# A change to a kernel

A Trainium2 kernel in Tile. Each change is traced through the code before it is run; then its result is given, and at the end why.

## The inputs

From the reference program:

~~~python
D_MODEL = 1024
BATCH = 1
SEQ = 512
DEPTH = 1
N_META = 16
BLOCK_Q = 128
EPS = 1e-6
NEG_INF = -1e30
SSM_WIDTH = D_MODEL // 2
SSM_GROUP = 16
SSM_GROUPS = SSM_WIDTH // SSM_GROUP
SSM_STATE = 64
DT_MIN = 1e-3
DT_MAX = 1e-1
ATT_HEADS = 4
QK_DIM = 64
V_DIM = 2 * QK_DIM
ATT_WIDTH = ATT_HEADS * V_DIM
QK_COLS = ATT_HEADS * 2 * QK_DIM
IN_COLS = SSM_WIDTH + 2 * QK_COLS + ATT_WIDTH + 2 * D_MODEL
SPLITS = (SSM_WIDTH,
          SSM_WIDTH + QK_COLS,
          SSM_WIDTH + 2 * QK_COLS,
          SSM_WIDTH + 2 * QK_COLS + ATT_WIDTH,
          SSM_WIDTH + 2 * QK_COLS + ATT_WIDTH + D_MODEL)
D_FF = ((8 * D_MODEL // 3 + 127) // 128) * 128
CONV_W = 3
DEPTH_2 = 2
CHUNK = 64
D_MIX = D_MODEL
GROUP_W = D_MIX // 4
NORM_EPS = 1e-6
MASK_VALUE = -1e30
GATE_FLOOR = 1e-20
A_KERNEL = 31
B_HEADS = 4
B_DK = GROUP_W // B_HEADS
B_DV = GROUP_W // B_HEADS
C_HEADS = 4
C_HEADDIM = GROUP_W // C_HEADS
C_GROUPS = 2
C_STATE = 128
C_CONV = 4
D_HEADS = 4
D_Q_RANK = 256
def setup_inputs(seed=0):
    out = dict(first_inputs(seed))
    for name, value in second_inputs(seed + 1).items():
        if name != "x":
            out[name + "_2"] = value
    return out
def setup_inputs(seed=0):
    import zlib
    import numpy as np
    out = dict(_drawn_inputs(seed))
    spreads = {}
    factors = {'ssm_a_re': 8.0,
     'ssm_a_im': 2.803,
     'ssm_log_dt': 2.808,
     'ssm_b_re': 3.942,
     'ssm_b_im': 3.935,
     'ssm_c_re': 3.981,
     'ssm_c_im': 3.941,
     'ssm_glu_b': 8.0,
     'q_norm_g': 4.218,
     'k_norm_g': 4.335,
     'subln_g': 3.981,
     'conv_b': 6.959,
     'post_norm_g_2': 3.042,
     'a_dw_b_2': 4.817,
     'a_ln_g_2': 8.0,
     'a_ln_b_2': 8.0,
     'a_pw_b_2': 5.95,
     'b_norm_g_2': 6.365,
     'c_norm_g_2': 3.848,
     'd_qa_g_2': 8.0,
     'd_kva_g_2': 8.0}
    for name, (base, spread) in spreads.items():
        noise = np.random.default_rng([zlib.crc32(name.encode()), seed]).standard_normal(out[name].shape)
        drawn = base * np.exp(spread * noise) if base else spread * noise
        out[name] = jnp.asarray(drawn.astype(out[name].dtype))
    for name, factor in factors.items():
        out[name] = (out[name] * factor).astype(out[name].dtype)
    return out
~~~

## The kernel

This version passes the check below. Parts that the changes do not touch are left out, as marked.

~~~python
from contextlib import ExitStack
import numpy as np
import concourse.bass as bass
import concourse.tile as tile
from concourse import mybir
F32 = mybir.dt.float32
F32R = mybir.dt.float32r
I32 = mybir.dt.int32
AF = mybir.ActivationFunctionType
ALU = mybir.AluOpType
AX = mybir.AxisListType
T = 528
HT = 264
NM = 16
S = 512
GW = 1024
# ... lines 17 to 23 stand in the diff
def rev(x):
    return reversed(list(enumerate(x)))
class Layout:
    def __init__(self):
        self.off = {}
        self.n = 0
    def add(self, name, w):
        self.off[name] = (self.n, w)
        self.n += w
def _cols(v):
    v = np.asarray(v)
    return np.ascontiguousarray(v.reshape(-1, 128).T)
def vec_parts(d):
    parts = []
    def put(name, a):
        a = np.asarray(a, np.float32)
        parts.append((name, a.reshape(128, -1)))
    put("n1g", _cols(d["norm1_g"][0]))
    put("n2g", _cols(d["norm2_g"][0]))
    put("qg", np.tile(d["q_norm_g"][0], 2))
    put("kg", np.tile(d["k_norm_g"][0], 2))
    put("slg", d["subln_g"][0])
    put("glub", _cols(d["ssm_glu_b"][0]))
    put("cw", np.stack([_cols(d["conv_w"][0][k]) for k in range(3)], 1))
# ... lines 48 to 53 left out
    dd = d["ssm_d"][0].reshape(16, 32).T
# ... lines 55 to 87 left out
def big_consts():
    q = np.arange(128)[:, None]
    c = np.arange(T)[None, :]
# ... lines 91 to 93 left out
def const_parts():
# ... lines 95 to 99 left out
    qm = np.arange(128)[:, None]
    km = np.arange(16)[None, :]
    dm = (qm - km).astype(np.float32)
    put("distm", np.where(dm >= 0, dm, np.float32(2.56e32)))
# ... lines 104 to 106 left out
    dm = np.zeros((128, 2, 16))
    for p in range(32):
        dm[p, p // 16, p % 16] = 1.0
    put("dmask", dm)
# ... lines 111 to 129 left out
OFF2 = dict(a_val=0, a_glu=256, a_gate=512, b_q=768, b_f=1024, b_i=1280, b_gate=1536, c_xbc=1792, c_dt=2560,
# ... lines 131 to 136 left out
def blk(W, ks, c0, c1):
    n = c1 - c0
    w = W[ks[0] * 128:(ks[-1] + 1) * 128, c0:c1]
    return w.reshape(len(ks), 128, n).transpose(1, 0, 2).reshape(128, len(ks) * n)
# ... lines 141 to 143 left out
def weight_order():
# ... lines 145 to 157 left out
    for n in range(8):
        o.append(("wo", n))
# ... lines 160 to 164 left out
    for l in range(2):
# ... lines 166 to 168 left out
        f("b_f", 2), f("b_q", 2), f("kvm", 2), f("d_cq", 2), f("b_i", 2)
# ... lines 170 to 176 left out
        for n in range(8):
            o.append(("out2t" if l else "out2", (l, n)))
    return o
def pack_weights(d, order):
    gs = []
    k8 = list(range(8))
    for kind, i in order:
        if kind == "u":
            g = blk(d["w_in"][0], [2 * i, 2 * i + 1], 0, 512)
        elif kind == "in":
            g = blk(d["w_in"][0], k8, i * 128, i * 128 + 128)
        elif kind == "glu":
            g = blk(d["ssm_glu_w"][0], [0, 1, 2, 3], i * 256, i * 256 + 256)
        elif kind == "so":
            g = np.concatenate([blk(d["w_ssm_out"][0], [0, 1, 2, 3], i * 128, i * 128 + 128),
                                blk(d["w_att_out"][0], [0, 1, 2, 3], i * 128, i * 128 + 128)], 1)
        elif kind == "wo":
            g = blk(d["w_o"][0], k8, i * 128, i * 128 + 128)
        elif kind == "up":
            g = blk(d["w_up"][0], k8, i * 128, i * 128 + 128)
        elif kind == "dn":
            a, b, n = i
            g = blk(d["w_down"][0], list(range(a, b)), n * 128, n * 128 + 128)
        elif kind == "in2":
# ... lines 201 to 213 left out
        elif kind == "sm":
# ... lines 215 to 226 left out
        elif kind == "pw":
            g = blk(d["a_pw_w_2"][i], [0, 1], 0, 256)
        elif kind == "out2":
            l, n = i
            g = blk(d["w_out_2"][l], k8, n * 128, n * 128 + 128)
        elif kind == "out2t":
# ... lines 233 to 240 left out
def pack(d):
# ... lines 242 to 245 left out
    xT = np.ascontiguousarray(h.T.reshape(8, 128, T))
# ... lines 247 to 262 left out
class Build:
# ... lines 264 to 267 left out
    def __init__(self, ctx, tc, ap, dbg=None):
# ... lines 269 to 272 left out
        self.vl, self.cl = layouts()
        ec = ctx.enter_context
        self.cp = ec(tc.tile_pool(name="cp", bufs=1))
        self.up = ec(tc.tile_pool(name="up", bufs=1))
        self.wp = ec(tc.tile_pool(name="wp", bufs=4))
        self.sp = ec(tc.tile_pool(name="sp", bufs=4))
        self.dp = ec(tc.tile_pool(name="dp", bufs=1, space=bass.MemoryType.DRAM))
        self.pp = ec(tc.tile_pool(name="pp", bufs=1, space=bass.MemoryType.PSUM))
        self.free_units = list(range(self.NU))
        self.owner = {}
        self.nid = 0
        self.worder = weight_order()
        self.wq = []
        self.tasks = []
        self.wnext = 0
    def chain(self):
        first = []
        def mm(**kw):
            i = self.nc.tensor.matmul(**kw)
            if first:
                self.tc.keep_in_program_order(i)
            first.append(i)
        return mm
    def uid(self, s):
        self.nid += 1
        return f"{s}{self.nid}"
    def unit(self, dt=F32, nm="u"):
        if not self.free_units:
            import collections, re
            print('UNITS', collections.Counter(re.sub(r'\d+$', '', x[2]) for x in self.owner.values()))
        i = self.free_units.pop(0)
        t = self.up.tile([128, T], dt, tag=f"u{i}", name=self.uid(nm))
        self.owner[id(t)] = (i, t, nm)
        return t
    def free(self, *ts):
        for t in ts:
            i = self.owner.pop(id(t))[0]
            self.free_units.append(i)
    def psum(self, tag, bufs):
        return self.pp.tile([128, 512], F32, tag=tag, name=self.uid(tag), bufs=bufs)
    def pj(self):
        return self.psum("pj", 3)
    def sA(self):
        return self.psum("sA", 2)
    def sB(self):
        return self.psum("sB", 2)
    def so(self):
        return self.psum("so", 1)
    def small(self, w, dt=F32, tag=None, bufs=None):
        kw = {} if bufs is None else {"bufs": bufs}
        return self.sp.tile([128, w], dt, tag=tag or f"s{w}", name=self.uid("s"), **kw)
    def const(self, shape, nm, dt=F32):
        return self.cp.tile(shape, dt, tag=nm, name=nm)
    def v(self, name, a=0, b=None):
        o, w = self.vl.off[name]
        return self.vec[:, o + a:o + (w if b is None else b)]
    def c(self, name, a=0, b=None):
        o, w = self.cl.off[name]
        return self.cst[:, o + a:o + (w if b is None else b)]
# ... lines 332 to 340 left out
    def pump(self):
        for g in list(self.tasks):
            if next(g, self) is self:
                self.tasks.remove(g)
    def drain(self):
        while self.tasks:
            self.pump()
    def _fetch(self, ahead=HP):
        nc = self.nc
        i = self.wnext
        self.wnext += 1
        kind, a = self.worder[i]
        n = GW
        if kind == "dn":
            n = (a[1] - a[0]) * 128
        elif kind == "pw" or kind == "sm" and a[1] == 0:
            n = 512
        with self.tc.high_priority(offset=ahead):
            raw = self.wp.tile([128, GW], F32, tag="wr", name=self.uid("wr"), bufs=3)
            h = self.wp.tile([128, GW], F32R, tag="wh", name=self.uid("wh"))
            l = self.wp.tile([128, GW], F32R, tag="wl", name=self.uid("wl"))
            cs = [slice(0, n)] if i else [slice(0, 512), slice(512, GW)]
            for c in cs:
                nc.sync.dma_start(out=raw[:, c], in_=self.ap["wst"][i, :, c])
            eng = nc.gpsimd if self.lpool(i, kind, a) else nc.vector
            for c in cs:
                nc.scalar.activation(out=h[:, c], in_=raw[:, c], func=AF.Copy)
                eng.tensor_tensor(out=l[:, c], in0=raw[:, c], in1=h.bitcast(F32)[:, c], op=ALU.subtract)
        self.wq.append((self.worder[i], h, l))
# ... lines 370 to 380 stand in the diff
        k, h, l = self.wq.pop(0)
        assert k == key, (k, key)
        return h, l
    def mm3(self, out, wh, wl, w0, M, nk, xs, sl, kstep=128, mid=False):
        mm = self.nc.tensor.matmul
        for k in range(nk):
            if mid and k == nk // 2:
                self.pump()
            a = wh[:, w0 + k * kstep:w0 + k * kstep + M]
            b = wl[:, w0 + k * kstep:w0 + k * kstep + M]
            xh, xl = xs[k]
            mm(out=out, lhsT=a, rhs=xh[:, sl], start=k == 0, stop=False)
            mm(out=out, lhsT=a, rhs=xl[:, sl], start=False, stop=False)
            mm(out=out, lhsT=b, rhs=xh[:, sl], start=False, stop=k == nk - 1)
    def projh(self, w, w0, nk, xs, kstep=128, halves=H1, mid=False):
        for sl in halves:
            if mid and sl.start > NM:
                self.tick()
            p = self.pj()[:, :sl.stop - sl.start]
            self.mm3(p, w[0], w[1], w0, 128, nk, xs, sl, kstep)
            yield sl, p
    def split(self, src, n0=0, n1=T):
        nc = self.nc
        xh = self.unit(F32R, "xh")
        xl = self.unit(F32R, "xl")
        nc.scalar.activation(out=xh[:, n0:n1], in_=src, func=AF.Copy)
        nc.vector.tensor_tensor(out=xl[:, n0:n1], in0=src, in1=xh.bitcast(F32)[:, n0:n1], op=ALU.subtract)
        return xh, xl
    def split_scale(self, src, scale, xh, xl):
        self.nc.scalar.activation(out=xh, in_=src, func=AF.Copy, scale=scale)
# ... lines 411 to 419 left out
    def rsq(self, ss, scale, eps, w, add=None):
        V = self.nc.vector
        P = ss.shape[0]
        m, y, t, h = (self.small(w, tag=f"rq{w}", bufs=8)[:P] for _ in range(4))
        if add is None:
# ... lines 425 to 428 left out
        V.tensor_scalar(out=ti, in0=m.bitcast(I32), scalar1=1, scalar2=None, op0=ALU.arith_shift_right)
        V.tensor_scalar(out=yi, in0=ti, scalar1=-1.0, scalar2=float(0x5f3759df), op0=ALU.mult, op1=ALU.add)
        V.tensor_scalar(out=h, in0=m, scalar1=-0.5, scalar2=None, op0=ALU.mult)
# ... lines 432 to 438 left out
    def ns_add(self, st, n, src, hs, eng):
        nc = self.nc
        if n == 0:
            nc.scalar.activation(out=st["A"][:, hs], in_=src, func=AF.Square)
        else:
            s = self.unit()
            nc.scalar.activation(out=s[:, hs], in_=src, func=AF.Square)
# ... lines 446 to 471 left out
    def split_g(self, xn, n, x, g, hs):
        xh, xl = xn[n]
# ... lines 474 to 503 left out
    def u_stage(self):
        nc = self.nc
        V = nc.vector
        mm = nc.tensor.matmul
        g = self.v("n1g")
        full = slice(0, T)
# ... lines 510 to 516 left out
        ws = [self.weights(("u", j)) for j in range(4)]
        self.tc.keep_in_program_order(nc.sync.dma_start(out=self.u_lam[:, :256], in_=self.ap["s5p"][:, 1024:1280]))
        self.tc.keep_in_program_order(nc.sync.dma_start(out=self.dist, in_=self.ap["big"]))
        for k in range(8):
# ... lines 521 to 526 left out
            for (n, hf), p in zip(tiles, ps):
                sl = slice(hf * HT, hf * HT + HT)
                c = slice((k % 2) * 512 + n * 128, (k % 2) * 512 + n * 128 + 128)
                h, lo = ws[k // 2][0][:, c], ws[k // 2][1][:, c]
# ... lines 531 to 544 left out
        for (n, hf), p in zip(tiles, ps):
# ... lines 546 to 549 left out
        self.xn = xg
        return U
    def range_red(self, y, k, x, shift, sp=None):
        V = self.nc.vector
# ... lines 554 to 558 left out
        if sp is None:
# ... lines 560 to 562 left out
        V.tensor_scalar(out=k, in0=k, scalar1=MAG, scalar2=None, op0=ALU.add)
        V.tensor_scalar(out=k, in0=k, scalar1=-MAG, scalar2=None, op0=ALU.add)
        V.scalar_tensor_tensor(out=y, in0=k, scalar=-C1, in1=x, op0=ALU.mult, op1=ALU.add)
        V.scalar_tensor_tensor(out=y, in0=k, scalar=-C2, in1=y, op0=ALU.mult, op1=ALU.add)
        V.scalar_tensor_tensor(out=y, in0=k, scalar=-C3, in1=y, op0=ALU.mult, op1=ALU.add)
        if sp is None:
# ... lines 569 to 571 left out
        V.tensor_scalar(out=y, in0=y, scalar1=3.1415925, scalar2=-3.1415925, op0=ALU.min, op1=ALU.max)
# ... lines 573 to 585 left out
        V = nc.vector
# ... lines 587 to 605 left out
        V.tensor_mul(out=ar, in0=are, in1=dt)
        V.tensor_mul(out=th, in0=aim, in1=dt)
# ... lines 608 to 620 left out
        V.tensor_mul(out=L[:, 1], in0=cs, in1=mag.unsqueeze(1).to_broadcast([128, 2, 16]))
# ... lines 622 to 624 left out
        V.tensor_mul(out=ta, in0=L[:, 2], in1=L[:, 1])
        V.tensor_sub(out=L[:, 3, 0], in0=ta[:, 0], in1=ta[:, 1])
        V.tensor_mul(out=tb[:, 0], in0=L[:, 2, 0], in1=L[:, 1, 1])
        V.tensor_mul(out=tb[:, 1], in0=L[:, 2, 1], in1=L[:, 1, 0])
        V.tensor_add(out=L[:, 3, 1], in0=tb[:, 0], in1=tb[:, 1])
# ... lines 630 to 632 left out
        V.tensor_mul(out=r4, in0=mag, in1=mag)
        V.tensor_mul(out=r4, in0=r4, in1=r4)
# ... lines 635 to 644 left out
        V.tensor_mul(out=t1, in0=are, in1=are)
        V.tensor_mul(out=t2, in0=aim, in1=aim)
        V.tensor_add(out=den, in0=t1, in1=t2)
        V.reciprocal(out=den, in_=den)
        V.tensor_scalar(out=nre, in0=LR[:, 1], scalar1=-1.0, scalar2=None, op0=ALU.add)
        V.tensor_mul(out=t1, in0=nre, in1=are)
        V.tensor_mul(out=t2, in0=LI[:, 1], in1=aim)
        V.tensor_add(out=t1, in0=t1, in1=t2)
        V.tensor_mul(out=fr, in0=t1, in1=den)
        V.tensor_mul(out=t1, in0=LI[:, 1], in1=are)
        V.tensor_mul(out=t2, in0=nre, in1=aim)
        V.tensor_sub(out=t1, in0=t1, in1=t2)
        V.tensor_mul(out=fi, in0=t1, in1=den)
# ... lines 658 to 670 left out
        V.tensor_mul(out=w1, in0=br, in1=frb)
        V.tensor_mul(out=w2, in0=bi, in1=fib)
        V.tensor_sub(out=bbr, in0=w1, in1=w2)
        V.tensor_mul(out=w1, in0=bi, in1=frb)
        V.tensor_mul(out=w2, in0=br, in1=fib)
        V.tensor_add(out=bbi, in0=w1, in1=w2)
# ... lines 677 to 682 left out
        V.tensor_tensor(out=dmv, in0=self.c("dmask").unsqueeze(1).to_broadcast([128, 16, 32]),
                        in1=self.v("sd").unsqueeze(2).to_broadcast([128, 16, 32]), op=ALU.mult)
# ... lines 685 to 693 left out
    def s5_prep(self, q):
        nc = self.nc
        V, G = nc.vector, nc.gpsimd
# ... lines 697 to 704 left out
        nc.scalar.activation(out=ct[:, :, :32], in_=ca, func=AF.Copy)
        nc.scalar.activation(out=stt[:, :, :32], in_=sa, func=AF.Copy)
# ... lines 707 to 719 left out
        def outer(dst, j0, br, bi, neg):
# ... lines 721 to 724 left out
            for t, (x1, x2, op) in zip(dst, (((lr, b_r), (li, b_i), 0), ((lr, b_i), (li, b_r), 1))):
# ... lines 726 to 744 left out
        for src in (Pr, Pi):
# ... lines 746 to 749 left out
            nc.scalar.activation(out=t[:, :512], in_=p, func=AF.Copy)
# ... lines 751 to 759 left out
        V.tensor_tensor(out=Ks, in0=p[:, :128], in1=self.dmv[:, pr].rearrange("p a c -> p (a c)"), op=ALU.add)
# ... lines 761 to 782 left out
    def s5_main(self, q, U, st):
        nc = self.nc
        V, G = nc.vector, nc.gpsimd
# ... lines 786 to 814 left out
        V.tensor_tensor(out=w(m[0], 0), in0=w(Zr, 0), in1=w(CT, 0), op=ALU.mult)
        G.tensor_tensor(out=w(m[1], 0), in0=w(Zi, 0), in1=w(ST, 0), op=ALU.mult)
        V.tensor_tensor(out=w(Zr, 0), in0=w(Zr, 0), in1=w(ST, 0), op=ALU.mult)
        G.tensor_tensor(out=w(Zi, 0), in0=w(Zi, 0), in1=w(CT, 0), op=ALU.mult)
        Sr, Si = CT, ST
        V.tensor_tensor(out=w(Sr, 1), in0=w(m[0], 0), in1=w(m[1], 0), op=ALU.subtract)
        V.tensor_tensor(out=w(Si, 1), in0=w(Zr, 0), in1=w(Zi, 0), op=ALU.add)
# ... lines 822 to 828 left out
        for a in range(2):
            p = self.sA()
            for kk in range(2):
# ... lines 832 to 834 left out
                ws = slice(k * 128, k * 128 + 128)
                nc.tensor.matmul(out=o, lhsT=st["Tz"][:, ws], rhs=U[:, cs], start=True, stop=False)
                nc.tensor.matmul(out=o, lhsT=st["Or"][:, ws], rhs=Sr[:, cs], start=False, stop=False)
                nc.tensor.matmul(out=o, lhsT=st["Oi"][:, ws], rhs=Si[:, cs], start=False, stop=True)
            nc.scalar.activation(out=ys[:, a * HT:a * HT + HT], in_=p[:, :HT], func=AF.Copy)
# ... lines 840 to 855 left out
    def s5_proj(self, w, w0, xs, kstep):
        for hf in range(2):
            p = self.pj()[:, :2 * (T // 4 - 2)]
# ... lines 859 to 861 left out
        xs = []
        for k in range(4):
            y = self.ycs[k]
            with self.tc.issue_after(self.last):
                self.nc.scalar.activation(out=y, in_=y, func=AF.Gelu_apprx_tanh)
            xs.append(self.split(y))
        self.hb = self.const([128, 4], "s_hb")
        self.nc.vector.tensor_scalar(out=self.hb, in0=self.v("glub"), scalar1=0.5, scalar2=None, op0=ALU.mult)
        return xs
    def glu(self, n, w, xs):
        t = self.unit()
        for hf, p in self.s5_proj(w, (n % 2) * 128, xs, 256):
            self.nc.scalar.activation(out=self.ph(t)[:, 2 * hf:2 * hf + 2], in_=p.rearrange("p (j c) -> p j c", j=2), func=AF.Tanh,
                                      bias=self.hb[:, n:n + 1], scale=0.5)
        self.nc.vector.scalar_tensor_tensor(out=self.ph(t), in0=self.ph(t), scalar=1.0, in1=self.ph(self.ycs[n]), op0=ALU.add, op1=ALU.mult)
        xh, xl = self.unit(F32R, "xh"), self.unit(F32R, "xl")
        tv, hv, lv = (self.ph(x) for x in (t, xh, xl))
        self.nc.scalar.activation(out=hv, in_=tv, func=AF.Copy, scale=0.5)
        self.nc.vector.scalar_tensor_tensor(out=lv, in0=tv, scalar=0.5, in1=hv.bitcast(F32), op0=ALU.mult, op1=ALU.subtract)
        self.free(t, self.ycs[n])
        return xh, xl
    def evac(self, f, w, hs):
        for sl, p in self.projh(w, 0, 8, self.xn, halves=hs, mid=True):
            self.nc.vector.tensor_tensor(out=f[:, sl], in0=p, in1=self.r[:, sl], op=ALU.mult)
# ... lines 886 to 902 stand in the diff
        yield
        dst[i] = p
    def k_parts(self, f):
        nc = self.nc
        ks = []
        for j in range(2):
            a, b = (slice(o * 64, o * 64 + 64) for o in (j, 1 - j))
            t = self.unit(F32R, "ks")
            nc.scalar.activation(out=t[a], in_=f[a], func=AF.Copy)
            nc.gpsimd.tensor_tensor(out=t[b], in0=f[a], in1=t[a].bitcast(F32), op=ALU.subtract)
            ks.append(t)
        return ks
    def q_parts(self, f):
        nc = self.nc
        qs = []
        lo = self.unit(F32R, "ql")
        for j in range(2):
            a, b = (slice(o * 64, o * 64 + 64) for o in (j, 1 - j))
            t = self.unit(F32R, "qq")
            nc.scalar.activation(out=t[a, :S], in_=f[a, NM:], func=AF.Copy)
            nc.scalar.activation(out=t[b, :S], in_=f[a, NM:], func=AF.Copy)
            nc.gpsimd.tensor_tensor(out=lo[a, :S], in0=f[a, NM:], in1=t[a, :S].bitcast(F32), op=ALU.subtract)
            qs.append(t)
# ... lines 926 to 928 left out
        V = nc.vector
# ... lines 930 to 932 left out
        V.tensor_tensor(out=t, in0=lv[:, :, 0], in1=lv[:, :, 1], op=ALU.mult)
        e = self.const([128, 2], "le")
        V.tensor_reduce(out=e, in_=t, axis=AX.X, op=ALU.add)
        nc.scalar.activation(out=e, in_=e, func=AF.Exp)
        self.nlam = self.const([128, 1], "nlam")
        V.tensor_sub(out=self.nlam, in0=e[:, 1:2], in1=e[:, 0:1])
        V.tensor_scalar(out=self.nlam, in0=self.nlam, scalar1=-0.2, scalar2=None, op0=ALU.add)
# ... lines 940 to 944 left out
        V.tensor_scalar(out=self.qg, in0=self.v("qg"), scalar1=0.125, scalar2=None, op0=ALU.mult)
        self.slg = self.const([128, 1], "slgs")
        V.tensor_scalar(out=self.slg, in0=self.v("slg"), scalar1=1.0 - 0.2, scalar2=None, op0=ALU.mult)
    def v_fill(self, w, i):
        f = self.unit()
        self.evac(f, w, H1)
        self.spawn(self.v_tokens(f, i))
    def v_tokens(self, f, i):
# ... lines 953 to 957 left out
        nc.scalar.activation(out=vt[:, :512], in_=pt, func=AF.Copy)
# ... lines 959 to 963 left out
    def attention_meta(self):
        nc = self.nc
        V = nc.vector
        yield
        pp = [self.sB() for _ in range(2)]
        for h in range(4):
            for j in range(2):
                sl = slice(j * 64, j * 64 + 64)
                nc.tensor.matmul(out=pp[j][:16, h * 16:h * 16 + 16], lhsT=self.qm[sl, h], rhs=self.km[sl, h],
# ... lines 973 to 979 left out
        V.tensor_reduce(out=mx, in_=s3, axis=AX.X, op=ALU.max)
        V.tensor_tensor(out=s3, in0=s3, in1=mx.unsqueeze(2).to_broadcast([16, 8, 16]), op=ALU.subtract)
        nc.scalar.activation(out=s[:16, :128], in_=s[:16, :128], func=AF.Exp)
        V.tensor_reduce(out=mx, in_=s3, axis=AX.X, op=ALU.add)
        V.reciprocal(out=mx, in_=mx)
        m2 = mx.rearrange("p (h j) -> p h j", j=2)
        V.tensor_scalar(out=m2[:, :, 1], in0=m2[:, :, 1], scalar1=self.nlam[:16], scalar2=None, op0=ALU.mult)
        V.tensor_tensor(out=s3, in0=s3, in1=mx.unsqueeze(2).to_broadcast([16, 8, 16]), op=ALU.mult)
        w = s[:16, 128:192].rearrange("p (h k) -> p h k", h=4)
        V.tensor_tensor(out=w, in0=s4[:, :, 0], in1=s4[:, :, 1], op=ALU.add)
# ... lines 990 to 993 left out
        V.tensor_copy(out=s[:16, 192:256], in_=pt[:16, :64])
# ... lines 995 to 1001 left out
        nc.scalar.activation(out=sq[:16, :512], in_=po[:16], func=AF.Square)
        V.tensor_reduce(out=ss, in_=sq[:16, :512].rearrange("p (h d) -> p h d", h=4), axis=AX.X, op=ALU.add)
        r = self.rsq(ss, 1.0 / 128, EPS, 4)
        V.tensor_tensor(out=sq[:16, :512].rearrange("p (h d) -> p h d", h=4), in0=po[:16].rearrange("p (h d) -> p h d", h=4),
                        in1=r.unsqueeze(2).to_broadcast([16, 4, 128]), op=ALU.mult)
# ... lines 1007 to 1011 left out
        V.tensor_copy(out=self.om, in_=pt[:, :64])
# ... lines 1013 to 1015 left out
    def meta_out(self, h):
        xh, xl = self.yatt[h]
        self.split_scale(self.om[:, h * 16:h * 16 + 16], self.slg, xh[:, :NM], xl[:, :NM])
    def attention_head(self, h, qs, ks):
        nc = self.nc
        V = nc.vector
        while qs[h] is None or ks[h] is None or self.vts[h] is None or (h and h - 1 not in self.heads_scored):
            yield
        q, k, vt = qs[h], ks[h], self.vts[h]
# ... lines 1025 to 1031 left out
        def scores(i):
# ... lines 1033 to 1039 left out
            for n, c in enumerate(cs):
# ... lines 1041 to 1046 left out
                for j in range(2):
                    m = mx[:, 8 + j:9 + j] if n else mc[j]
                    V.tensor_tensor_reduce(out=pj[i, j][:, c], in0=p[j][:, :c.stop - c.start],
                                           in1=bias[:, T - W + c.start:T - W + c.stop], scale=-1.0,
# ... lines 1051 to 1062 left out
        def weights(i):
# ... lines 1064 to 1070 left out
            nc.scalar.activation(out=wt[:, :(i + 1) * 128], in_=pt[:, :(i + 1) * 128], func=AF.Copy)
# ... lines 1072 to 1096 left out
        s = self.unit()
        ss = self.small(8, tag="ass", bufs=2)
        nc.scalar.activation(out=s[:, :S], in_=po, func=AF.Square)
        V.tensor_reduce(out=ss[:, :4], in_=s[:, :S].rearrange("p (i d) -> p i d", i=4), axis=AX.X, op=ALU.add)
        V.tensor_tensor(out=ss[:, 4:], in0=sm[:, :4], in1=sm[:, :4], op=ALU.mult)
        V.tensor_scalar(out=ss[:, 4:], in0=ss[:, 4:], scalar1=EPS, scalar2=None, op0=ALU.mult)
        r = self.rsq(ss[:, :4], 1.0 / 128, None, 4, add=ss[:, 4:])
        V.tensor_tensor(out=s[:, :S].rearrange("p (i d) -> p i d", i=4), in0=po.rearrange("p (i d) -> p i d", i=4),
                        in1=r.unsqueeze(2).to_broadcast([128, 4, 128]), op=ALU.mult)
        yield
        yield
        pt = self.sB()
        self.transposes(pt, lambda j: s[:, j * 128:j * 128 + 128])
        self.yatt[h] = xh, xl = self.unit(F32R, "xh"), self.unit(F32R, "xl")
        self.split_scale(pt, self.slg, xh[:, NM:], xl[:, NM:])
        self.free(s)
        self.heads_done.append(h)
        if self.om is not None:
            self.meta_out(h)
    def block1(self):
        nc = self.nc
        V, G = nc.vector, nc.gpsimd
        self.setup()
        U = self.u_stage()
# ... lines 1121 to 1126 stand in the diff
        self.yatt = [None] * 4
        s5 = [self.s5_task(q, U[q]) for q in range(4)]
        next(s5[0])
        self.spawn(s5[0])
        self.step = 0
        def tick():
            self.step += 1
            if self.step in self.S5_STARTS:
                self.spawn(s5[self.S5_STARTS.index(self.step) + 1])
            self.pump()
        self.tick = tick
        for n in range(4):
            self.qk_fill(self.weights(("in", 8 + n)), self.v("kg"), ks, self.km, n)
            tick()
            self.qk_fill(self.weights(("in", 4 + n)), self.qg, qs, self.qm, n)
            tick()
            self.v_fill(self.weights(("in", 12 + n)), n)
            self.spawn(self.attention_head(n, qs, ks))
            tick()
        self.spawn(self.attention_meta())
        gates = []
        def gate_fill(n):
            t = self.unit(F32, "gs")
            self.evac(t, self.weights(("in", 16 + n)), HG)
            self.last = nc.scalar.activation(out=t[:, T0:], in_=t[:, T0:], func=AF.Tanh, scale=0.5).ins
            gates.append(t)
            tick()
        for n in range(self.GLU_AT):
            gate_fill(n)
        self.free(self.u_bb, self.u_c, *self.u_s5, *self.cta)
        xs = self.glu_in()
        for n in range(self.GLU_AT, self.GLU_AT + 2):
            gate_fill(n)
        yssm = []
        for n in range(4):
            if n % 2 == 0:
                w = self.weights(("glu", n // 2))
            yssm.append(self.glu(n, w, xs))
            if n % 2:
                tick()
        for x in xs:
            self.free(*x)
        for n in range(self.GLU_AT + 2, 16):
            gate_fill(n)
        for x in self.xn:
            self.free(*x)
        self.drain()
        self.free(self.r, self.dist, self.vm)
        self.hT = [self.unit(F32, "hT") for _ in range(8)]
# ... lines 1176 to 1180 left out
        for n in range(8):
            w = self.weights(("so", n))
            g, ta = gss[n], gas[n]
            for i, p in self.s5_proj(w, 0, yssm, 128):
                gv = g.rearrange("p (c h i) -> p h c i", h=2, i=2)[:, i, T0 // 4:]
                V.scalar_tensor_tensor(out=gv, in0=gv, scalar=1.0, in1=p.rearrange("p (i c) -> p c i", i=2)[:, T0 // 4 - 2:],
                                       op0=ALU.add, op1=ALU.mult)
            for sl, p in self.projh(w, 512, 4, yatt, halves=HG):
                V.scalar_tensor_tensor(out=ta[:, sl], in0=ta[:, sl], scalar=1.0, in1=p, op0=ALU.add, op1=ALU.mult)
            G.tensor_tensor(out=g[:, T0:], in0=g[:, T0:], in1=ta[:, T0:], op=ALU.add)
            xh, xl = self.unit(F32R, "xh"), self.unit(F32R, "xl")
            self.split_scale(g[:, T0:], 0.5, xh[:, T0:], xl[:, T0:])
            mixed.append((xh, xl))
            self.dump("mixed2", g[:, T0:], lambda d: d[n * 128:(n + 1) * 128, T0:])
# ... lines 1195 to 1198 left out
        xn = self.xn_new()
        for n in range(8):
            w = self.weights(("wo", n))
            for sl, p in self.projh(w, 0, 8, mixed, halves=HG):
                V.tensor_tensor(out=self.hT[n][:, sl], in0=self.hT[n][:, sl], in1=p, op=ALU.add)
            x = self.hT[n][:, T0:]
            self.split_g(xn, n, x, self.v("n2g"), slice(T0, T))
            self.ns_add(st, n, x, slice(T0, T), G)
        self.ln_exp_table()
        for n in range(8):
            self.dump("h1", self.hT[n][:, T0:], lambda d: d[n * 128:(n + 1) * 128, T0:])
# ... lines 1210 to 1212 left out
        self.ffn(xn, st)
    def ffn_conv(self, t, s):
        nc = self.nc
        V = nc.vector
        cw = self.v("cw").rearrange("p (k t) -> p k t", k=3)
        c = self.unit()
        V.tensor_scalar(out=c[:, :S], in0=s[:, 16:T], scalar1=cw[:, 2, t:t + 1], scalar2=self.v("cb", t, t + 1),
# ... lines 1220 to 1226 left out
    def ffn(self, xn, st):
        nc = self.nc
        V, G = nc.vector, nc.gpsimd
        r = st["R"]
        for a, b in FFN_PARTS:
            acts = []
            for t in range(a, b):
                w = self.weights(("up", t))
                ps = list(self.projh(w, 0, 8, xn, halves=HG))
                if t == 0:
                    self.ns_finish(st, slice(T0, T))
# ... lines 1238 to 1241 left out
                G.tensor_tensor(out=c[:, :S], in0=c[:, :S], in1=r[:, NM:], op=ALU.mult)
                w = self.weights(("up", 22 + t))
                pb = self.pj()
                self.mm3(pb, w[0], w[1], 0, 128, 8, xn, slice(NM, T))
# ... lines 1246 to 1249 left out
            if last:
                for x in xn:
# ... lines 1252 to 1254 left out
                self.xn = self.xn_new()
            for n in range(8):
# ... lines 1257 to 1259 left out
                x = self.hT[n][:, NM:]
                V.tensor_tensor(out=x, in0=x, in1=p, op=ALU.add)
                if last:
                    self.split_g(self.xn, n, x, self.v("preg0"), slice(0, S))
# ... lines 1264 to 1269 left out
        V = nc.vector
# ... lines 1271 to 1279 left out
        V.tensor_copy(out=ang, in_=pos[:, :S])
        V.tensor_scalar(out=ang, in0=ang, scalar1=self.c("invf"), scalar2=None, op0=ALU.mult)
# ... lines 1282 to 1313 left out
    def fm(self, l, nm, i):
        w = self.weights(("in2", (l, nm, i)))
        p = self.pj()
        self.mm3(p, w[0], w[1], 0, 128, 8, self.xn, slice(0, S), mid=True)
        return p
    def tm(self, l, nm, N=256):
        mm = self.nc.tensor.matmul
        ws = [self.weights(("in2", (l, nm, i))) for i in range(2)]
        for b in range(2):
            p = self.pj()
            for u in range(2):
# ... lines 1325 to 1328 left out
                for k in range(8):
                    c = slice((k % 4) * 256, (k % 4) * 256 + N)
                    h, lo = ws[k // 4][0][:, c], ws[k // 4][1][:, c]
                    xh, xl = self.xn[k]
# ... lines 1333 to 1339 left out
    def conf_conv(self, l, ths):
        nc = self.nc
        V, G = nc.vector, nc.gpsimd
        for i in range(2):
            while ths[i] is None:
# ... lines 1345 to 1350 left out
            nc.scalar.activation(out=e[:, n0:S], in_=th[:, :S - n0], func=AF.Copy, scale=aw[:, i, 30 - n0:31 - n0])
            rest = list(range(n0 + 1, 31))
            for o in range(1, n0):
                V.scalar_tensor_tensor(out=c[:, o:S], in0=th[:, :S - o], scalar=aw[:, i, 30 - o:31 - o], in1=c[:, o:S],
                                       op0=ALU.mult, op1=ALU.add)
                if o % self.TAPS == 0:
                    if rest:
                        k = rest.pop(0)
                        t = self.unit()
                        nc.scalar.activation(out=t[:, :S - k], in_=th[:, :S - k], func=AF.Copy, scale=aw[:, i, 30 - k:31 - k])
# ... lines 1361 to 1369 left out
    def conf_rest(self, l):
# ... lines 1371 to 1378 left out
        for b in range(2):
# ... lines 1380 to 1388 left out
            nc.scalar.activation(out=ln[b][:, :S], in_=pt, func=AF.Copy)
# ... lines 1390 to 1544 left out
    def hgrn_score(self, D, X, li, m):
# ... lines 1546 to 1548 left out
        if 1 < m < 64:
            p = self.sB()
            for w in range(4):
                ws = slice(w * 128, w * 128 + 128)
                mm(out=p[:, ws], lhsT=a[:, ws], rhs=c[:, ws], start=True, stop=True)
# ... lines 1554 to 1562 left out
        for w in range(4):
            for hh, sl in rev(hs):
                if m == 1:
                    ws = slice(w * 128, w * 128 + 128)
                    chain(out=p[hh][:, ws], lhsT=a[sl, ws], rhs=c[sl, ws], start=True, stop=True)
# ... lines 1568 to 1570 left out
        for hh in range(2):
# ... lines 1572 to 1574 left out
            else:
                nc.scalar.activation(out=self.v4(D[hh])[0:64, :, 64:128],
                                     in_=p[hh][:64, :256].rearrange("p (w t) -> p w t", w=4), func=AF.Copy)
    def hgrn_task(self, l, i, q_, k_, b_):
# ... lines 1579 to 1613 left out
        nc.scalar.activation(out=kt[:, :384], in_=pt[:, :384], func=AF.Copy)
# ... lines 1615 to 1648 left out
        nc.scalar.activation(out=s[:, :S], in_=po, func=AF.Square)
# ... lines 1650 to 1680 left out
    def ssd_dt(self, l, m):
# ... lines 1682 to 1712 left out
        nc.scalar.activation(out=self.hsel, in_=js[:, 4:8], func=AF.Copy)
# ... lines 1714 to 1718 left out
        nc.scalar.activation(out=bd[:16, :S], in_=m[:16, :S], func=AF.Copy)
# ... lines 1720 to 1744 left out
    def ssd_group(self, l, g):
# ... lines 1746 to 1748 left out
        while self.dtt is None:
# ... lines 1750 to 1774 left out
        nc.scalar.activation(out=bt[:, :384], in_=pt[:, :384], func=AF.Copy, scale=0.25)
# ... lines 1776 to 1824 left out
        nc.scalar.activation(out=s[:, :S], in_=y[:, :S], func=AF.Square)
# ... lines 1826 to 1836 left out
    def tok_norm(self, src, n, w, scale):
# ... lines 1838 to 1841 left out
        for b in range(2):
            v = src[b][:, :S].rearrange("p (u c) -> p u c", u=2)[:, :, :w]
            sv = s[:, :2 * w].rearrange("p (u c) -> p u c", u=2)
            nc.scalar.activation(out=sv, in_=v, func=AF.Square)
# ... lines 1846 to 1857 left out
    def mla_kv(self, l, m):
        nc = self.nc
        V, G = nc.vector, nc.gpsimd
        ks = [self.unit(F32, "mk") for _ in range(4)]
# ... lines 1862 to 1874 left out
        for h in range(4):
            if h % 2:
                V.tensor_copy(out=ks[h][64:96, :S], in_=pk[:32])
            else:
                nc.scalar.activation(out=ks[h][64:96, :S], in_=pk[:32], func=AF.Copy)
        self.xk = self.lora(m, 0, self.v(f"kvag{l}"))
        self.free(*m)
        self.mks = ks
# ... lines 1883 to 1890 left out
    def mla_proj(self, w0, w1):
# ... lines 1892 to 1895 left out
        ks, xk, xq = self.mks, self.xk, self.xq
        qs = [self.unit(F32, "mq") for _ in range(4)]
        for t in range(2):
            p = self.pj()
            self.mm3(p, w0[0], w0[1], t * 128, 128, 2, xq, slice(0, S), kstep=256)
            for hh in range(2):
                nc.scalar.activation(out=qs[t * 2 + hh][:64, :S], in_=p[hh * 64:hh * 64 + 64], func=AF.Copy, scale=SC)
            self.pump()
        pr = self.pj()
        self.mm3(pr, w1[0], w1[1], 0, 128, 2, xq, slice(0, S))
        px = self.pj()
        self.mm3(px, w1[0], w1[1], 256, 128, 2, xq, slice(0, S))
        for x in xq:
            self.free(*x)
        ro, t = self.unit(), self.unit()
        V.tensor_tensor(out=ro[:, :S], in0=pr, in1=self.cosT, op=ALU.mult)
        V.tensor_tensor(out=t[:, :S], in0=px, in1=self.sinT, op=ALU.mult)
        G.tensor_tensor(out=ro[:, :S], in0=ro[:, :S], in1=t[:, :S], op=ALU.add)
        for h in range(4):
            nc.scalar.activation(out=qs[h][64:96, :S], in_=ro[h * 32:h * 32 + 32, :S], func=AF.Copy, scale=SC)
        self.free(ro, t)
        self.pump()
        for t in range(2):
# ... lines 1919 to 1925 stand in the diff
            p = self.pj()
            for u in range(2):
                j = t * 2 + u
                o = p[:, u * 256:u * 256 + 256]
                sl = slice(j * 128, j * 128 + 128)
                wh, wl = w1[0][:, 768:1024], w1[1][:, 768:1024]
                mm(out=o, lhsT=xk[0][:, sl], rhs=wh, start=True, stop=False)
                mm(out=o, lhsT=xk[0][:, sl], rhs=wl, start=False, stop=False)
                mm(out=o, lhsT=xk[1][:, sl], rhs=wh, start=False, stop=True)
            v = self.unit(F32, "mv")
            nc.scalar.activation(out=v[:, :S], in_=p, func=AF.Copy)
            vt.append(v)
        self.free(*xk)
        self.pump()
        return qs, ks, vt
    def mla_attend(self, l, qs, ks, vt):
        nc = self.nc
        V, G = nc.vector, nc.gpsimd
        mm = nc.tensor.matmul
        ys = [self.unit(F32, "yd") for _ in range(2)]
        st = {}
        def score(i, h):
            W = 128 * (i + 1)
# ... lines 1949 to 1951 left out
            mm(out=p[:, :W], lhsT=qs[h][:96, i * 128:i * 128 + 128], rhs=ks[h][:96, :W], start=True, stop=True)
# ... lines 1953 to 1958 left out
        def turn(i, h):
# ... lines 1960 to 1966 left out
            else:
                nc.scalar.activation(out=wt[:, :W], in_=pt[:, :W], func=AF.Copy)
# ... lines 1969 to 1988 left out
        for n in range(19):
# ... lines 1990 to 1995 left out
            if n == 15:
                self.free(*qs, *ks)
# ... lines 1998 to 2009 left out
    def layer(self, l):
        nc = self.nc
        V, G = nc.vector, nc.gpsimd
        x = [h[:, NM:] for h in self.hT]
# ... lines 2014 to 2020 left out
        if l:
            ps = self.lead
            self.rt, self.rth = self.ns_tok(st)
        else:
            ps = []
            for nm, i in (("b_f", 0), ("b_f", 1), ("b_q", 0)):
                ps.append(self.fm(l, nm, i))
                if not i and nm == "b_f":
# ... lines 2029 to 2038 left out
        def copy(p, b, n=256):
            u = self.unit()
            for j in range(2):
                c = slice(j * 256, j * 256 + n)
                nc.scalar.activation(out=u[:, c], in_=p[:, c], func=AF.Copy, scale=self.rt[:, 2 * b + j:2 * b + j + 1])
# ... lines 2044 to 2052 left out
        q1 = self.zr(self.fm(l, "b_q", 1))
# ... lines 2054 to 2102 left out
        while self.xa is None:
            self.pump()
        self.conf_out(l, w)
        for xx in self.xn:
# ... lines 2107 to 2118 left out
        def out2(n, w, hs):
# ... lines 2120 to 2126 left out
                mm(out=p, lhsT=a, rhs=xh[:, hs], start=q == 0, stop=False)
                mm(out=p, lhsT=a, rhs=xl[:, hs], start=False, stop=False)
                mm(out=p, lhsT=b, rhs=xh[:, hs], start=False, stop=q == 7)
            nc.scalar.activation(out=os[n][:, hs], in_=p, func=AF.Copy, scale=pg[:, n:n + 1])
            self.ns_add(st, n, p, hs, V)
        for n in range(5):
            out2(n, self.weights(("out2", (l, n))), slice(0, S))
        self.ln_exp_table()
        ws = [self.weights(("out2", (l, n))) for n in range(5, 8)]
        self.st = self.ns_new()
        self.xn = self.xn_new()
        for hs in H2:
            for n in range(5, 8):
                out2(n, ws[n - 5], hs)
            r = self.ns_finish(st, hs)
            for n in range(8):
                o = os[n][:, hs]
                V.tensor_tensor(out=o, in0=o, in1=r[:, hs], op=ALU.mult)
                E = G if n % 3 == 0 else V
                E.tensor_tensor(out=x[n][:, hs], in0=x[n][:, hs], in1=o, op=ALU.add)
                self.split_g(self.xn, n, x[n][:, hs], self.v("preg1"), hs)
            for n in range(8):
                self.ns_add(self.st, n, x[n][:, hs], hs, V if n % 2 else G)
        ws = [self.weights(("in2", (1, nm, i))) for nm, i in (("b_f", 0), ("b_f", 1), ("b_q", 0))]
# ... lines 2151 to 2163 stand in the diff
        for xx in ys:
            self.free(*xx)
        self.ns_free(st)
        self.free(*os)
    def out2_tok(self, x):
        nc = self.nc
        V = nc.vector
        mm = nc.tensor.matmul
        pg = [self.unit(F32, "pg") for _ in range(2)]
        for f in range(2):
            nc.scalar.dma_start(out=pg[f][:, :S], in_=self.ap["pgr"][:, f * 512:f * 512 + 512])
        xt = [[self.unit(F32, "xt") for _ in range(2)] for _ in range(4)]
        o = [[self.unit(F32, "po") for _ in range(2)] for _ in range(4)]
        ss = [self.small(4, tag="o2s", bufs=4) for _ in range(4)]
        def part(p, w, n, j, c0, c1, start, stop):
            for q in range(2):
                k = OUT2T[n % 4][q]
                c = slice(q * 512 + c0, q * 512 + c1)
                xh, xl = (u[:, j * 128:j * 128 + 128] for u in self.ys[k])
                mm(out=p, lhsT=xh, rhs=w[0][:, c], start=start and q == 0, stop=False)
                mm(out=p, lhsT=xh, rhs=w[1][:, c], start=False, stop=False)
                mm(out=p, lhsT=xl, rhs=w[0][:, c], start=False, stop=stop and q == 1)
        def evac(p, f, j, c0, c1, a):
            s = self.unit()
            nc.scalar.activation(out=s[:, c0:c1], in_=p, func=AF.Square, accum_out=a)
            self.free(s)
            V.tensor_tensor(out=o[j][f][:, c0:c1], in0=p, in1=pg[f][:, c0:c1], op=ALU.mult)
        ps = [self.pj(), self.pj(), self.pj(), self.so()]
        for n in range(4):
            w = self.weights(("out2t", (1, n)))
# ... lines 2194 to 2196 left out
            for j in (n % 2 * 2, n % 2 * 2 + 1):
                pt = self.sB()
                self.transposes(pt, lambda t: x[f * 4 + t][:, j * 128:j * 128 + 128])
                nc.scalar.activation(out=xt[j][f][:, :S], in_=pt, func=AF.Copy)
        self.ln_exp_table()
        for j in range(4):
            t = ss[j]
            evac(ps[j], 0, j, 0, S, t[:, 0:1])
            V.tensor_scalar(out=t[:, 2:3], in0=t[:, 0:1], scalar1=1.0 / 1024, scalar2=EPS, op0=ALU.mult, op1=ALU.add)
        ws = [self.weights(("out2t", (1, n))) for n in range(4, 8)]
        for j in range(4):
            t = ss[j]
            cs = [(0, S)] if j < 3 else [(0, 256), (256, S)]
            for c0, c1 in cs:
                p = self.sA()[:, :c1 - c0]
                for n in range(4):
                    part(p, ws[n], n, j, c0, c1, n == 0, n == 3)
                evac(p, 1, j, c0, c1, t[:, 1:2])
# ... lines 2215 to 2224 left out
def set_units(X):
    seen = {}
    for a, b in X.values():
        seen[id(a)] = a
        seen[id(b)] = b
    return list(seen.values())
# ... lines 2231 to 2237 left out
def kernel(**inputs):
    import concourse.bacc as bacc
    from concourse.bass_utils import run_bass_kernel_spmd
# ... lines 2241 to 2243 left out
    for name in _INS:
        a = packed[name]
        arrays[f"in_{name}"] = a
        ap[name] = nc.dram_tensor(f"in_{name}", a.shape, mybir.dt.from_np(a.dtype), kind="ExternalInput").ap()
    ap["out"] = nc.dram_tensor("out", (4, 128, 1024), F32, kind="ExternalOutput").ap()
# ... lines 2249 to 2253 left out
~~~

## The check

Each version is built for the chip and then run in the instruction-level simulator with its race detector on. The run must end, and the outputs must be finite and agree with the reference within bounds. A version can fail by a data race, a semaphore race, a deadlock, NaN or inf, wrong values, a read of memory that it has not written, or a refusal by the build. The simulator fills memory that was never written with NaN and refuses most reads of bytes that still belong to an earlier tile. Tile gives a tile its slot at its first write; tiles of one tag take their slots in the order in which the code first writes them, while other ready work may be reordered; a deadlock over slots is found when the kernel is built. The race detector takes semaphore waits and drains, with what follows from them, as order. Queue order serves between TensorE's matmuls and transposes, except in the row-tile case below; on another engine it does not order a compute instruction's write after an earlier compute instruction's read, whatever the distance. It also counts as data races, when nothing orders them, two engines on one PSUM bank and 32-partition quadrant, reads included; two matmuls from different row tiles of one tiling mode into one bank and quadrant; and two Pool instructions in which different Q7 cores both read or both write the same 16 partitions, the cores being counted from each operand's start partition. A wait on an engine's compute instruction covers its earlier compute instructions. Most reads of SBUF or PSUM bytes last written under another tensor's name are refused, padding included.

## Change 1, to the kernel above

~~~diff
--- before.py
+++ after.py
@@ -17,7 +17,7 @@
 NQ = 4
 EPS = 1e-6
 H1 = [slice(0, 272), slice(272, T)]
-T0 = 12
+T0 = 14
 NZ = 3
 HG = [slice(T0, 272), slice(272, T)]
 H2 = [slice(0, 256), slice(256, S)]
@@ -370,11 +370,11 @@
     def lpool(self, i, kind, a):
         if kind == "u":
             return a % 2
-        if kind in ("out2", "out2t", "wo") or kind == "in2" and a[1] in ("b_f", "b_q"):
+        if kind in ("out2", "out2t", "wo") or kind == "in2" and a[1] == "b_f":
             return False
         if kind == "dn" and a[1] == 22:
             return False
-        return i >= 16 or i % 2 == 1
+        return i >= 16 or i % 2 == 0
     def weights(self, key):
         while len(self.wq) < 4 and self.wnext < len(self.worder):
             self._fetch()
@@ -886,17 +886,20 @@
     def qk_fill(self, w, g, dst, dm, i):
         f = self.unit(F32, "qk")
         s = self.unit()
-        self.evac(f, w, H1)
-        self.nc.scalar.activation(out=s, in_=f, func=AF.Square)
+        hs = HG if dm is self.qm else H1
+        c = slice(hs[0].start, T)
+        self.evac(f, w, hs)
+        self.nc.scalar.activation(out=s[:, c], in_=f[:, c], func=AF.Square)
         self.spawn(self.qk_norm(f, s, g, dst, dm, i))
     def qk_norm(self, f, s, g, dst, dm, i):
         yield
-        for sl in H1:
+        for sl in HG if dm is self.qm else H1:
             pn = self.sB()[:, :sl.stop - sl.start]
             self.nc.tensor.matmul(out=pn, lhsT=self.c("b64"), rhs=s[:, sl], start=True, stop=True)
             self.rsqrt(pn, s[:, sl], self.eps6)
             self.nc.vector.scalar_tensor_tensor(out=f[:, sl], in0=f[:, sl], scalar=g, in1=s[:, sl], op0=ALU.mult, op1=ALU.mult)
-        self.nc.gpsimd.tensor_copy(out=dm[:, i], in_=f[:, :NM])
+        c = slice(T0 if dm is self.qm else 0, NM)
+        self.nc.gpsimd.tensor_copy(out=dm[:, i, c], in_=f[:, c])
         self.free(s)
         p = self.k_parts(f) if dm is self.km else self.q_parts(f)
         self.free(f)
@@ -1121,6 +1124,7 @@
         self.lam_setup()
         self.vm = self.unit(F32, "vm")
         self.qm, self.km = self.const([128, 4, NM], "qm"), self.const([128, 4, NM], "km")
+        G.memset(self.qm, 0.0)
         self.ycs = [None] * 4
         self.heads_done, self.heads_scored, self.om = [], set(), None
         qs, ks, self.vts = [None] * 4, [None] * 4, [None] * 4
@@ -1919,7 +1923,7 @@
             p = self.pj()
             self.mm3(p, w1[0], w1[1], 512 + t * 128, 128, 1, [xk], slice(0, S))
             nc.scalar.activation(out=ks[t * 2][:64, :S], in_=p[0:64], func=AF.Copy)
-            V.tensor_copy(out=ks[t * 2 + 1][:64, :S], in_=p[64:128])
+            nc.scalar.activation(out=ks[t * 2 + 1][:64, :S], in_=p[64:128], func=AF.Copy)
         self.pump()
         vt = []
         for t in range(2):
@@ -2151,13 +2155,16 @@
         self.lead = [self.pj(), self.pj(), self.so()]
         mm = nc.tensor.matmul
         for hs in H2:
-            for k in range(8):
-                xh, xl = self.xn[k]
-                c = slice(k * 128, k * 128 + 128)
-                for w, p in zip(ws, self.lead):
-                    mm(out=p[:, hs], lhsT=w[0][:, c], rhs=xh[:, hs], start=k == 0, stop=False)
-                    mm(out=p[:, hs], lhsT=w[0][:, c], rhs=xl[:, hs], start=False, stop=False)
-                    mm(out=p[:, hs], lhsT=w[1][:, c], rhs=xh[:, hs], start=False, stop=k == 7)
+            for a in range(2):
+                for k in range(8):
+                    xh, xl = self.xn[k]
+                    c = slice(k * 128, k * 128 + 128)
+                    for w, p in zip(ws, self.lead):
+                        if a == 0:
+                            mm(out=p[:, hs], lhsT=w[0][:, c], rhs=xh[:, hs], start=k == 0, stop=False)
+                        else:
+                            mm(out=p[:, hs], lhsT=w[0][:, c], rhs=xl[:, hs], start=False, stop=False)
+                            mm(out=p[:, hs], lhsT=w[1][:, c], rhs=xh[:, hs], start=False, stop=k == 7)
             self.ns_finish(self.st, hs)
         for n in range(8):
             self.dump(f"x{l}", x[n], lambda d: d[n * 128:n * 128 + 128])
~~~

### Trace

1. The hunks, in order.
- a. `T0` goes from 12 to 14. `HG` becomes `[14:272, 272:528]`. Every `T0:`, `T0 // 4` and `slice(T0, T)` in `block1` and `ffn` moves with it.
- b. `lpool` picks GpSimd or VectorE for the `wl` subtract. `b_q` loses its exemption, and the parity flips for `i < 16`. SBUF tags `wr`, `wh`, `wl`.
- c. `qk_fill` and `qk_norm` cover only `HG` columns for q. The copy into `qm` shrinks to columns `T0:16`. PSUM tags `pj`, `sB`.
- d. New `G.memset(self.qm, 0.0)` on the const tile `[128, 4, 16]`.
- e. `mla_proj`: the copy of `p[64:128]` moves from VectorE to ScalarE.
- f. The `lead` matmuls split into two passes, `a = 0` and `a = 1`, on banks `pj`, `pj`, `so`.

2. Hunk a, the writers of the gate tiles. `gate_fill` takes `t = self.unit(F32, "gs")`, a fresh `[128, 528]` tile under a new name. It has two writes:
- `self.evac(t, ..., HG)` writes `f[:, sl]` for `sl` in `HG`.
- The Tanh writes `t[:, T0:]` in place.

With `T0 = 12`, columns 12..527 were written. With `T0 = 14`, columns 14..527 are written, and columns 0..13 never are under this name. Half widths are 258 and 256, both within the 512 columns of a `pj` bank.

3. Hunk a, the reader in the `so` loop. The lines are:

`gv = g.rearrange("p (c h i) -> p h c i", h=2, i=2)[:, i, T0 // 4:]`

`V.scalar_tensor_tensor(out=gv, in0=gv, scalar=1.0, in1=p.rearrange("p (i c) -> p c i", i=2)[:, T0 // 4 - 2:], ...)`

The column is `4c + 2h + i`, with `c` in 0..131.
- Old: `12 // 4 = 3`, first column `4·3 = 12`, exactly the first written column.
- New: `14 // 4 = 3` still, so `c` starts at 3.

`s5_proj` yields `hf` = 0, 1 with `p` of width `2 * (132 - 2) = 260`. `p` viewed as `c = 130, i = 2` and sliced from 1 leaves 129 values of `c`. `gv` has 132 − 3 = 129. The shapes agree, so the build has no mismatch to refuse here.

4. Running that loop for `n = 0`.
- Trip `h = 0`: `c = 3` gives columns 12 and 13; `c = 4` gives 16 and 17; `c = 131` gives 524 and 525.
- Trip `h = 1`: `c = 3` gives 14 and 15; `c = 131` gives 526 and 527.

Is `g` a gate tile? `g, ta = gss[n], gas[n]`, and the lines that form `gss` and `gas` (1176 to 1180) are left out. The printed lines show 16 `gate_fill` calls appending to `gates`, 8 + 8 uses in this loop, the `(tanh + 1) * p` form, and `g[:, T0:]` as the range consumed afterwards. On those lines `g` is a `gs` unit.

`in0=gv` on trip `h = 0` therefore reads columns 12 and 13 of all 128 partitions. Step 2 shows no write to them under the `gs` name. The unit slots `u{i}` are recycled through `free_units` many times before the gates, so those 8 bytes per partition were last written by an earlier tile. The check refuses such a read. This holds on every schedule and repeats for `n = 1..7`.

5. Would the values have mattered? The next readers are `G.tensor_tensor(out=g[:, T0:], ...)` and `split_scale(g[:, T0:], ...)`, columns 14 onward. Columns 12 and 13 would not reach the output. The fault is the read itself, not a wrong result.

6. The rest of hunk a. `ta[:, sl]` over `HG` reads 14..527, written by its own `gate_fill`. `mixed` is written on `T0:` and read by `projh(..., halves=HG)`. `split_g` and `ns_add` use `slice(T0, T)`, and `ffn` projects over `HG`. These match.

`ffn_conv` has `CONV_W = 3` and output from column 16, so it needs columns 14 and 15 at the lowest; 14 suffices. Its other taps and lines 1238 to 1241 are left out. The f32r operands start at element 14 with count 258, both even and 4-byte aligned. `mid and sl.start > NM` is false for 14 as for 12, so the tick count is unchanged.

7. Hunks c and d.
- For q, `evac` writes `f[:, 14:528]`; Square reads and writes `c = 14:528`.
- `qk_norm` reads `s[:, sl]` over `HG` into `sB` slices of 258 and 256 columns.
- The GpSimd copy reads `f[:, 14:16]`, and `q_parts` reads `f[a, NM:]`. All are inside the written range.
- For k, `H1[0].start = 0`, so the full range is covered.

`attention_meta` reads `self.qm[sl, h]`, all 16 columns. Columns 0..13 come from the memset, issued in `block1` before any `qk_fill`; columns 14 and 15 come from the copy. The memset and copy are both Pool writes starting at partition 0, so each Q7 core keeps its own 16 partitions, and Tile tracks the write-after-write on the tile. Zero queries give scores of 0 and a finite softmax for meta rows 0..13, which no `HG` projection reads. This suspicion closes on `G.memset(self.qm, 0.0)`.

8. Hunk b. Both engines run `tensor_tensor` on `raw`, `h`, `l`, all in SBUF and all from partition 0. GpSimd touches no PSUM here. Each subtract depends on the DMA and the ScalarE copy through its tiles. Slot counts for `wr`, `wh`, `wl` are unchanged; only timing shifts.

9. Hunk e. ScalarE reads PSUM partitions 64..127 and writes `ks[...][:64]`. The printed `qs` copy, `in_=p[hh * 64:hh * 64 + 64]` into `[:64]`, has the same shift. ScalarE has PSUM read access, and the operand is fp32. Both readers of the bank are now one engine, so no pair of reading engines meets on it.

10. Hunk f. The Trainium skill, "PSUM — Partial Sum Buffer", states that the first matmul of a group clears the written-bits of its whole bank but not the data, and warns against two open groups in one bank.
- `hs = 0:256`: `a = 0, k = 0` starts each of the three banks; the other 7 + 16 matmuls accumulate; `a = 1, k = 7` stops.
- `hs = 256:512`: the start clears the bits of the bank, after the first group has ended. The same page states that matmuls complete in program order. The data of 0:256 stays.

The three `lead` tiles are separate banks. The sum has the same 24 terms in another order.

11. Weighing. Hunks b to f close on their own lines. The one fault is step 4: `T0 // 4` stays 3 while the writers retreat to column 14, so the first `scalar_tensor_tensor` of the `so` loop reads columns 12 and 13 of a gate tile that never wrote them. It is certain on every schedule, and no earlier fault was found. The stale columns feed nothing downstream, so a NaN or value report ranks below the refused read. The forecast is a stop on a read of unwritten or stale memory in `block1`.

Verdict before the run: it reads memory that it has not written, or goes out of bounds (chance of passing: 6 in 100).

### Result

The version read memory that it had not written, or went out of bounds.

~~~text
RuntimeError: Attempt to read data for sbuf tensor gs413_2354 (id: 330) accessed memory that's potentially conflicting with
  - u356_2056 (line 304, 
~~~

## Trying a fix

Step 4 found this. `gs413_2354` is a `gate_fill` tile; `u356_2056`, the conflicting earlier tile, carries "line 304" before the message is cut. Each half needs its own start: `c = 4` for half 0 and `c = 3` for half 1, keeping columns 12 and 13 unprojected.

~~~diff
--- before.py
+++ after.py
@@ -1187,6 +1187,7 @@
             g, ta = gss[n], gas[n]
             for i, p in self.s5_proj(w, 0, yssm, 128):
-                gv = g.rearrange("p (c h i) -> p h c i", h=2, i=2)[:, i, T0 // 4:]
-                V.scalar_tensor_tensor(out=gv, in0=gv, scalar=1.0, in1=p.rearrange("p (i c) -> p c i", i=2)[:, T0 // 4 - 2:],
+                c0 = (T0 + 3 - 2 * i) // 4
+                gv = g.rearrange("p (c h i) -> p h c i", h=2, i=2)[:, i, c0:]
+                V.scalar_tensor_tensor(out=gv, in0=gv, scalar=1.0, in1=p.rearrange("p (i c) -> p c i", i=2)[:, c0 - 2:],
                                        op0=ALU.add, op1=ALU.mult)
             for sl, p in self.projh(w, 512, 4, yatt, halves=HG):
~~~

Half 0 now starts at column 16 and half 1 at column 14, so every read lies in columns written by `gate_fill`, and all of `g[:, T0:]` is still updated. The shapes agree: 128 values of `c` on both sides for half 0, 129 for half 1. What remains is a fault hidden until now: a left-out use of `T0`, or a Pool ordering moved by the new `lpool` choice. A pass is more likely than not. Chance of passing: 76 in 100.

The patched version passed the check.

The pass confirms that the refused read came from the start column of half 0. The patch cures the fault: columns 12 and 13 are neither read nor written, and no order is added. Nothing of change 1 is given up, and no other printed line derives a start from `T0 // 4`. The lines of `s5_proj` that yield are left out; that it yields halves 0 and 1 is read from its `for hf in range(2)` and from its use in `glu`. Hunks b to f ran together, so none is proven alone; the patched version was not run on a chip.

## Why change 1 failed

The rule comes from the check: most reads of bytes last written under another tensor's name are refused, whether or not the value is used afterwards. Before the change, `T0 = 12` was a multiple of 4, so `c = T0 // 4` began half 0 exactly at the first written column.

By the printed code, the product lands back in columns 12 and 13, and later lines use `g[:, T0:]`, so only the checker objects (not run on a chip).

The trace in hindsight. Step 4 decided it. Step 1a is wrong in one point: it says that every `T0 // 4` moves with `T0`, but 14 // 4 is 3, as 12 // 4 was, which step 3 then states correctly. Step 4 took `g` to be a `gs` unit although the lines forming `gss` are left out; the tensor named in the message, and a repair that alters only the start of `gv` and its PSUM operand, bear it out. Step 6 rested on left-out taps of `ffn_conv`, and step 7 on left-out parts of `attention_meta`. The patched version keeps hunks b to f and `T0 = 14` and passes, which settles those doubts for the simulator.

To carry over. When a start-column constant changes, recompute every slice derived from it, those by integer division such as `T0 // 4` included, and check that every column a reader touches has been written under that tile's name.
